# A change to a kernel

A Trainium2 kernel in Tile. Each change is traced through the code before it is run; then its result is given, and at the end why.

## The inputs

From the reference program:

~~~python
D_MODEL = 1024
BATCH = 1
SEQ = 1024
DEPTH = 1
FOX_HEADS = 8
FOX_HEAD_DIM = 128
FOX_WIDTH = FOX_HEADS * FOX_HEAD_DIM
FOX_BLOCK = 128
GDN_HEADS = 8
GDN_HEAD_K = 128
GDN_HEAD_V = 128
GDN_K_WIDTH = GDN_HEADS * GDN_HEAD_K
GDN_V_WIDTH = GDN_HEADS * GDN_HEAD_V
GDN_CONV = 4
GDN_CONV_CH = 2 * GDN_K_WIDTH + GDN_V_WIDTH
GDN_CHUNK = 64
D_FF = 2816
FFN_CONV = 3
EPS = 1e-6
IN_SIZES = (FOX_WIDTH, FOX_WIDTH, FOX_WIDTH, FOX_HEADS,
            GDN_K_WIDTH, GDN_K_WIDTH, GDN_V_WIDTH, GDN_HEADS, GDN_HEADS, GDN_V_WIDTH,
            D_MODEL, D_MODEL)
D_IN = sum(IN_SIZES)
kernel_name = "fox_gdn_parallel_hybrid_convffn"
_drawn_inputs = setup_inputs
def setup_inputs(seed: int = 0) -> dict:
    key = jax.random.key(seed)
    ks = jax.random.split(key, 20)
    L, D = DEPTH, D_MODEL
    nrm = jax.random.normal
    x = nrm(ks[0], (BATCH, SEQ, D), jnp.float32)
    norm_mix = 1.0 + 0.05 * nrm(ks[1], (L, D), jnp.float32)
    w_in = nrm(ks[2], (L, D, D_IN), jnp.float32) * D ** -0.5
    fox_f_bias = 3.0 + 0.5 * nrm(ks[3], (L, FOX_HEADS), jnp.float32)
    gdn_conv_w = nrm(ks[4], (L, GDN_CONV, GDN_CONV_CH), jnp.float32) * GDN_CONV ** -0.5
    gdn_a_log = jnp.log(jax.random.uniform(ks[5], (L, GDN_HEADS), jnp.float32, 1.0, 16.0))
    dt = jnp.exp(jax.random.uniform(ks[6], (L, GDN_HEADS), jnp.float32, math.log(1e-3), math.log(1e-1)))
    gdn_dt_bias = dt + jnp.log(-jnp.expm1(-dt))
    gdn_norm = 1.0 + 0.05 * nrm(ks[7], (L, GDN_HEAD_V), jnp.float32)
    w_branch_fox = nrm(ks[8], (L, FOX_WIDTH, D), jnp.float32) * FOX_WIDTH ** -0.5
    w_branch_gdn = nrm(ks[9], (L, GDN_V_WIDTH, D), jnp.float32) * GDN_V_WIDTH ** -0.5
    w_out = nrm(ks[10], (L, D, D), jnp.float32) * D ** -0.5
    norm_ffn = 1.0 + 0.05 * nrm(ks[11], (L, D), jnp.float32)
    w_up = nrm(ks[12], (L, D, 2 * D_FF), jnp.float32) * D ** -0.5
    ffn_conv_w = nrm(ks[13], (L, FFN_CONV, 2 * D_FF), jnp.float32) * FFN_CONV ** -0.5
    w_down = nrm(ks[14], (L, D_FF, D), jnp.float32) * D_FF ** -0.5
    norm_final = 1.0 + 0.05 * nrm(ks[15], (D,), jnp.float32)
    return {"x": x, "norm_mix": norm_mix, "w_in": w_in, "fox_f_bias": fox_f_bias,
            "gdn_conv_w": gdn_conv_w, "gdn_a_log": gdn_a_log, "gdn_dt_bias": gdn_dt_bias,
            "gdn_norm": gdn_norm, "w_branch_fox": w_branch_fox, "w_branch_gdn": w_branch_gdn,
            "w_out": w_out, "norm_ffn": norm_ffn, "w_up": w_up, "ffn_conv_w": ffn_conv_w,
            "w_down": w_down, "norm_final": norm_final}
def setup_inputs(seed=0):
    import zlib
    import numpy as np
    out = dict(_drawn_inputs(seed))
    spreads = {}
    factors = {'gdn_norm': 3.276}
    for name, (base, spread) in spreads.items():
        noise = np.random.default_rng([zlib.crc32(name.encode()), seed]).standard_normal(out[name].shape)
        drawn = base * np.exp(spread * noise) if base else spread * noise
        out[name] = __import__('jax').numpy.asarray(drawn.astype(out[name].dtype))
    for name, factor in factors.items():
        out[name] = (out[name] * factor).astype(out[name].dtype)
    return out
~~~

## The kernel

This version passes the check below. Parts that the changes do not touch are left out, as marked.

~~~python
from contextlib import ExitStack
import numpy as np
import concourse.bass as bass
import concourse.tile as tile
from concourse import mybir
from concourse.masks import make_identity
F32 = mybir.dt.float32
F32R = mybir.dt.float32r
AF = mybir.ActivationFunctionType
ALU = mybir.AluOpType
AX = mybir.AxisListType
PSUM = bass.MemoryType.PSUM
DRAM = bass.MemoryType.DRAM
P = 128
S = 1024
D = 1024
KD = D // P
NT = S // P
H = 8
NB = S // P
FF = 2816
KF = FF // P
EPS = 1e-6
NEG = -1e30
NVG = 4
VGW = 262
QSCALE = 128.0 ** -0.5
def take(gen, n):
    for _ in range(n):
        if next(gen, DONE) is DONE:
            return False
    return True
def run(gen):
    while True:
        try:
            next(gen)
        except StopIteration as e:
            return e.value
def finish(gen):
    for _ in gen:
        pass
DONE = object()
class Block:
    def __init__(self, tc, a, out, dbg=None):
        self.tc, self.nc, self.a, self.out, self.dbg = tc, tc.nc, a, out, dbg or {}
    def dump(self, name, ap):
        if name in self.dbg:
            self.nc.sync.dma_start(self.dbg[name], ap)
    def split(self, hi, lo, src, lo_eng=None):
        nc = self.nc
        nc.scalar.copy(hi, src)
        (lo_eng or nc.vector).tensor_tensor(lo, src, hi.bitcast(F32), ALU.subtract)
    def operand(self, src, lo_eng=None):
        oh = self.wt.tile([P, 512], F32R, tag="oh", bufs=4, name="oh")
        ol = self.wt.tile([P, 512], F32R, tag="ol", bufs=4, name="ol")
        self.split(oh, ol, src, lo_eng or self.nc.gpsimd)
        return oh, ol
    def wload(self, src):
        wr = self.st.tile([P, 1024], F32, tag="wr", bufs=3, name="wr")
        self.nc.sync.dma_start(wr, src)
        return wr
    def wsplit(self, src, lo_eng=None):
        wr = self.wload(src)
        return [self.operand(wr[:, 512 * i:512 * (i + 1)], lo_eng) for i in range(2)]
    def dense(self, src, ah, al):
        nc = self.nc
        w = self.wsplit(src)
        ps = self.mm.tile([P, 1024], F32, tag="mm2", bufs=2, name="mm")
        for k in range(KD):
            w_h, w_l = (t[:, (k % 4) * P:(k % 4 + 1) * P] for t in w[k // 4])
            for lhs, act, first, last in ((w_h, ah, True, False), (w_h, al, False, False), (w_l, ah, False, True)):
                for j in range(2):
                    sl = slice(j * 512, (j + 1) * 512)
                    nc.tensor.matmul(ps[:, sl], lhs, act[:, k, sl],
                                     start=(first and k == 0), stop=(last and k == KD - 1))
                    yield
        return ps
    def block_product(self, ps, w, b, first):
        (w_h, w_l), (b_h, b_l) = w, b
        for k in range(4):
            sl = slice(k * P, (k + 1) * P)
            for i, (lhs, rhs) in enumerate(((w_h, b_h), (w_h, b_l), (w_l, b_h))):
                self.nc.tensor.matmul(ps, lhs[:, sl], rhs[:, k, :], start=(first and k == 0 and i == 0),
                                      stop=(k == 3 and i == 2), skip_group_check=True)
                yield
    def bank(self):
        return self.mm.tile([P, 512], F32, tag="mm", bufs=6, name="mm")
    def strassen_lead(self, job, blk):
        w1 = self.wload(job[0])
        b, a = self.bank(), self.bank()
        yield from self.block_product(a, self.operand(w1[:, 0:512]), blk["11"], True)
        yield from self.block_product(b, self.operand(w1[:, 512:1024]), blk["21"], True)
        return b, a
    def strassen(self, jobs, blk, lead=(), pace=1):
        nc, sx = self.nc, self.sx
        v, g = nc.vector, nc.gpsimd
        product, bank = self.block_product, self.bank
        def comb(x, y, op):
            t = sx.tile([P, 512], F32, tag="ws", bufs=4, name="ws")
            v.tensor_tensor(t, x, y, op)
            return t
        def operands(i, job):
            w1, w2 = self.wload(job[0]), self.wload(job[1])
            a11, a12, a21, a22 = w1[:, 0:512], w1[:, 512:1024], w2[:, 0:512], w2[:, 512:1024]
            if i >= len(lead):
                yield self.operand(a11)
                yield self.operand(a12)
            s1 = comb(a21, a22, ALU.add)
            s2 = comb(s1, a11, ALU.subtract)
            s3 = comb(a11, a21, ALU.subtract)
            s4 = comb(a12, s2, ALU.subtract)
            for t in (s1, s2, s3, s4):
                yield self.operand(t)
            yield self.operand(a22)
        def lookahead(n):
            queue = []
            for i, job in enumerate(jobs):
                for o in operands(i, job):
                    queue.append(o)
                    if len(queue) > n:
                        yield queue.pop(0)
            yield from queue
        def temp(tag):
            return sx.tile([P, 512], F32, tag=tag, bufs=1, name=tag)
        left, right = slice(0, 512), slice(512, 1024)
        ops = lookahead(2)
        rest = []
        def advance():
            n = pace
            while n and rest:
                if next(rest[0], DONE) is DONE:
                    rest.pop(0)
                else:
                    n -= 1
        for i, (_, _, done) in enumerate(jobs):
            c1 = sx.tile([P, S], F32, tag="c", bufs=self.nc_, name="c1")
            if i < len(lead):
                b, a = lead[i]
            else:
                b, a = bank(), bank()
                yield from product(a, next(ops), blk["11"], True)
            p1 = temp("x1")
            nc.scalar.copy(p1, a)
            advance()
            if i >= len(lead):
                yield from product(b, next(ops), blk["21"], True)
            v.tensor_tensor(c1[:, left], b, p1, ALU.add)
            advance()
            c = bank()
            yield from product(c, next(ops), blk["t1"], True)
            advance()
            yield from product(a, next(ops), blk["t2"], False)
            u = temp("x2")
            nc.scalar.copy(u, a)
            c2 = sx.tile([P, S], F32, tag="c", bufs=self.nc_, name="c2")
            u5 = temp("x3")
            v.tensor_tensor(u5, c, u, ALU.add)
            advance()
            d, e = bank(), bank()
            yield from product(d, next(ops), blk["t3"], True)
            v.tensor_tensor(c2[:, right], d, u5, ALU.add)
            advance()
            yield from product(e, next(ops), blk["22"], True)
            v.tensor_tensor(c1[:, right], e, u5, ALU.add)
            rest.append(done(0, c1))
            advance()
            yield from product(d, next(ops), blk["t4"], False)
            v.tensor_tensor(c2[:, left], d, u, ALU.add)
            rest.append(done(1, c2))
            advance()
        for r in rest:
            finish(r)
    def blocks(self, pool, names):
        return {n: tuple(pool.tile([P, 4, 512], F32R, name=f"b{n}{x}") for x in "hl") for n in names}
    def block_sums(self, blk, x12, x22, sl, pool):
        v, g = self.nc.vector, self.nc.gpsimd
        def temp():
            return pool.tile([P, 4, P], F32, tag="tt", bufs=3, name="tt")
        def put(n, t):
            self.split(blk[n][0][:, :, sl], blk[n][1][:, :, sl], t, g)
        def part(n, i):
            return blk[n][i][:, :, sl].bitcast(F32)
        t1 = temp()
        v.tensor_tensor(t1, x12, part("11", 0), ALU.subtract)
        v.tensor_tensor(t1, t1, part("11", 1), ALU.subtract)
        t2 = temp()
        v.tensor_tensor(t2, x22, t1, ALU.subtract)
        put("t2", t2)
        put("t1", t1)
        t3 = temp()
        v.tensor_tensor(t3, x22, x12, ALU.subtract)
        put("t3", t3)
        t4 = temp()
        v.tensor_tensor(t4, part("21", 0), t2, ALU.subtract)
        v.tensor_tensor(t4, t4, part("21", 1), ALU.add)
        put("t4", t4)
    def small(self):
        return self.ms.tile([P, 512], F32, tag="ms", bufs=self.nms, name="ms")
    def rsqrt(self, out, x, mul, add):
        nc = self.nc
        nc.gpsimd.tensor_scalar(out, x, float(mul), float(add), op0=ALU.mult, op1=ALU.add)
        n = out.shape[-1]
        nh = self.nhalf[:, 0:1]
        if len(out.shape) == 3:
            nh = nh.unsqueeze(2).to_broadcast([out.shape[0], out.shape[1], n])
        elif n > 1:
            nh = nh.to_broadcast([out.shape[0], n])
        nc.gpsimd.tensor_tensor(out, out, nh, ALU.pow)
    def run(self):
        tc = self.tc
        def pool(stack, name, **kw):
            return stack.enter_context(tc.tile_pool(name=name, bufs=1, reuse_waits="tile", **kw))
        with ExitStack() as ctx:
            self.cp = ctx.enter_context(tc.tile_pool(name="const", bufs=1))
            self.dr = ctx.enter_context(tc.tile_pool(name="scratch", bufs=1, space=DRAM))
            self.constants()
            ctx.enter_context(tc.manual_schedule(engines={mybir.EngineType.PE}))
            psum, left, right = ExitStack(), ExitStack(), ExitStack()
            def banks(n, mm=False):
                psum.close()
                self.ms = pool(psum, "ps_ms", space=PSUM)
                self.nms = n
                if mm:
                    self.mm = pool(psum, "ps_mm", space=PSUM)
            banks(8)
            blk = self.blocks(pool(right, "hn", side="right"), ("11", "21", "22"))
            blk = self.head_in(blk, right)
            banks(2, True)
            self.st = pool(right, "stream", side="right")
            self.wt = pool(right, "weights", side="right")
            self.sx = pool(right, "sums", side="right")
            self.nc_ = 2
            self.project(blk, lambda: pool(left, "fox_in"))
            right.close()
            banks(3)
            self.st = pool(ctx, "stream2", side="right")
            so, sc = ExitStack(), ExitStack()
            self.so = pool(so, "so", side="right")
            self.mix(pool(left, "fox"), pool(sc, "scan", side="right"))
            sc.close()
            left.close()
            self.wt = pool(ctx, "weights2")
            banks(4, True)
            self.z = []
            for half in (1, 0):
                zs = ExitStack() if half == 0 else left
                zp = pool(zs, f"z{half}")
                self.z.insert(0, [zp.tile([P, 512], F32, name=f"z{half}{e}") for e in range(KD)])
            self.merge(so)
            banks(2, True)
            blk = self.blocks(pool(right, "hn2", side="right"), ("11", "21", "22"))
            jobs, lead = self.mix_out(blk, zs, lambda: pool(left, "hn2t"))
            self.sx = pool(left, "sums2")
            self.nc_ = 3
            self.ffn_up(pool(left, "up"), jobs, blk, lead)
            left.close()
            right.close()
            psum.close()
            self.mm = pool(psum, "ps_mm3", space=PSUM)
            self.ffn_down()
            psum.close()
    def constants(self):
        nc, a, cp = self.nc, self.a, self.cp
        self.ident = cp.tile([P, P], F32, name="ident")
        make_identity(nc, self.ident)
        self.ones = cp.tile([P, P], F32, name="ones")
        nc.gpsimd.memset(self.ones, 1.0)
        self.tri = cp.tile([P, P], F32, name="tri")
# ... lines 269 to 271 left out
        self.nhalf = cp.tile([P, 1], F32, name="nhalf")
        nc.gpsimd.memset(self.nhalf, -0.5)
        def load(name, shape, src):
            t = cp.tile(shape, F32, name=name)
            nc.scalar.dma_start(t, src)
            return t
# ... lines 278 to 286 left out
    def norm_rows(self, xt, pool, tag):
        nc = self.nc
        xn = pool.tile([P, D], F32, tag=tag + "n", bufs=2, name="nxn")
        ss = pool.tile([P, 1], F32, tag=tag + "s", bufs=2, name="nss")
        nc.scalar.activation(xn, xt, AF.Square, accum_out=ss)
        rs = pool.tile([P, 1], F32, tag=tag + "r", bufs=2, name="nrs")
        self.rsqrt(rs, ss, 1.0 / D, EPS)
        nc.vector.tensor_scalar(xn, xt, rs, None, op0=ALU.mult)
        return xn
    def head_in(self, blk, right):
        tc, nc, a = self.tc, self.nc, self.a
        self.vd = self.dr.tile([S, D], F32, name="vd")
        self.sm = self.cp.tile([P, NT, 24], F32, name="sm")
        with tc.tile_pool(name="hin", bufs=1) as pool, ExitStack() as px:
            xp = px.enter_context(tc.tile_pool(name="xin", bufs=1))
            blk = dict(blk, **self.blocks(pool, ("12",)))
            def part(k, t):
                hi, lo = blk[f"{k // 4 + 1}{t // 4 + 1}"]
                sl = slice(t % 4 * P, (t % 4 + 1) * P)
                return hi[:, k % 4, sl], lo[:, k % 4, sl]
            def wgroup(g, eng):
                wh = pool.tile([P, KD * VGW], F32R, tag="vwh", bufs=2, name="vwh")
                wl = pool.tile([P, KD * VGW], F32R, tag="vwl", bufs=2, name="vwl")
                for q in range(4):
                    sl = slice(q * 2 * VGW, (q + 1) * 2 * VGW)
                    wr = pool.tile([P, 2 * VGW], F32, tag="vwr", bufs=4, name="vwr")
                    nc.sync.dma_start(wr, a["w_tok"][g][:, sl])
                    self.split(wh[:, sl], wl[:, sl], wr, eng)
                return wh, wl
            def rows(g, t, wh, wl):
                ps = self.small()
                o = ps[:, 0:VGW]
                for k in range(KD):
                    w_h, w_l = wh[:, k * VGW:(k + 1) * VGW], wl[:, k * VGW:(k + 1) * VGW]
                    hi, lo = part(k, t)
                    nc.tensor.matmul(o, hi, w_h, start=(k == 0), stop=False)
                    nc.tensor.matmul(o, hi, w_l, start=False, stop=False)
                    nc.tensor.matmul(o, lo, w_h, start=False, stop=(k == KD - 1))
                ev = pool.tile([P, VGW], F32, tag="vev", bufs=3, name="vev")
                nc.scalar.copy(ev, o)
                lo = 0
                if g == 0:
                    nc.vector.tensor_copy(self.sm[:, t, :], ev[:, 0:24])
                    lo = 24
                c0 = g * VGW + lo - 24
                nc.sync.dma_start(self.vd[t * P:(t + 1) * P, c0:c0 + VGW - lo], ev[:, lo:VGW])
            def columns(xn, t):
                tsl = slice(t % 4 * P, (t % 4 + 1) * P)
                for g in range(2):
                    ps = self.small()
                    for j in range(4):
                        k = 4 * g + j
                        nc.tensor.transpose(ps[:, j * P:(j + 1) * P], xn[:, k * P:(k + 1) * P], self.ident)
                    tmp = xp.tile([P, 4, P], F32, tag="xt", bufs=2, name="ntmp")
                    nc.vector.tensor_tensor(tmp, ps.rearrange("p (k t) -> p k t", k=4),
                                            self.nm[:, 4 * g:4 * g + 4].unsqueeze(2).to_broadcast([P, 4, P]), ALU.mult)
                    hi, lo = blk[f"{g + 1}{t // 4 + 1}"]
                    self.split(hi[:, :, tsl], lo[:, :, tsl], tmp)
            def whole(n, sl):
                t = pool.tile([P, 4, P], F32, tag="tw", bufs=2, name="tw")
                hi, lo = blk[n]
                nc.gpsimd.tensor_tensor(t, hi[:, :, sl].bitcast(F32), lo[:, :, sl].bitcast(F32), ALU.add)
                return t
            for t in range(NT):
                xt = xp.tile([P, D], F32, tag="x", bufs=3, name="xt")
# ... lines 352 to 359 left out
            blk.update(self.blocks(right.enter_context(tc.tile_pool(name="hnt", bufs=1, side="right", reuse_waits="tile")),
# ... lines 361 to 371 left out
    def scalars(self):
        tc, nc = self.tc, self.nc
        cp = self.cp
        def tl(name, h=H):
            return cp.tile([P, h, NT], F32, name=name)
        sm = self.sm
        def col(i):
            return sm[:, :, 8 * i:8 * i + 8].rearrange("p t h -> p h t")
        def bc(x, h=H):
            return x.unsqueeze(2).to_broadcast([P, h, NT])
# ... lines 382 to 384 left out
        self.rows_d = self.dr.tile([2 * H * NT, P], F32, name="rows")
        with tc.tile_pool(name="scal", bufs=1) as pool:
            def tw(name):
                return pool.tile([P, 2 * H, NT], F32, name=name)
# ... lines 389 to 401 left out
            coef = pool.tile([P, 2 * H], F32, name="coef")
# ... lines 403 to 435 left out
            rT = pool.tile([P, P], F32, name="rT")
# ... lines 437 to 440 left out
    def row(self, pool, i, tag, bufs, tiles=slice(0, NT)):
        r = pool.tile([P, (tiles.stop - tiles.start) * P], F32, tag=tag, bufs=bufs, name=tag)
        self.nc.sync.dma_start(
            r, self.rows_d[i * NT + tiles.start:i * NT + tiles.stop, :].rearrange("t c -> (t c)").partition_broadcast(P))
        return r
    def project(self, blk, fox_pool):
        tc, nc, a = self.tc, self.nc, self.a
        dr, cp = self.dr, self.cp
        def spill(name, n=H):
            return [dr.tile([P, S], F32, name=f"{name}{h}") for h in range(n)]
# ... lines 451 to 454 left out
        rk, self.rq, self.brk, self.brk2, self.kbn = (
            cp.tile([P, H, NB], F32, name=n) for n in ("rk", "rq", "brk", "brk2", "kbn"))
        gs = ExitStack()
        pool = gs.enter_context(tc.tile_pool(name="gin", bufs=1, reuse_waits="tile"))
        halves = (slice(0, 512), slice(512, 1024))
        def tanh_half(src, sl, pool, tag):
            th = pool.tile([P, 512], F32, tag=tag, bufs=2 if tag == "th" else 4, name="th")
            nc.scalar.activation(th, src[:, sl], AF.Tanh, scale=0.5)
            return th
        def conv(i, h):
            def gen(_, c):
                w = self.cw[:, i * H + h]
                r = pool.tile([P, S], F32, tag="r", bufs=4, name="r")
                nc.scalar.activation(r, c, AF.Copy, scale=w[:, 3:4])
                yield
                for s in (1, 2, 3):
                    nc.vector.scalar_tensor_tensor(r[:, s:], c[:, :S - s], w[:, 3 - s:4 - s], r[:, s:],
                                                   op0=ALU.mult, op1=ALU.add)
                    yield
                th = [tanh_half(r, sl, pool, "th") for sl in halves]
                yield
                for t, sl in zip(th, halves):
                    nc.vector.scalar_tensor_tensor(r[:, sl], t, 1.0, r[:, sl], op0=ALU.add, op1=ALU.mult)
                tiles[i, h] = r
                if i == 2:
                    queue.append(products(h))
            return gen
        def spilled(dst):
            def gen(_, c):
                nc.sync.dma_start(dst, c)
                yield
            return gen
        def gate(e):
            def gen(_, c):
                nc.scalar.activation(c, c, AF.Tanh, scale=0.5)
                nc.sync.dma_start(self.gt_d[e], c)
                yield
            return gen
        def gz(h):
            def gen(_, c):
                th = [tanh_half(c, sl, self.sx, "ws") for sl in halves]
                yield
                for t, sl in zip(th, halves):
                    nc.vector.scalar_tensor_tensor(c[:, sl], t, 1.0, c[:, sl], op0=ALU.add, op1=ALU.mult)
                nc.sync.dma_start(self.gz_d[h], c)
            return gen
        def products(h):
# ... lines 502 to 504 left out
            def tok(src, g, dst, ssum):
# ... lines 506 to 509 left out
                if dst is not None:
                    t = pool.tile([P, 512], F32, tag="sp", bufs=4, name="sp")
                    nc.scalar.copy(t, ps)
                    nc.sync.dma_start(dst[h][:, halves[g]], t)
                if ssum is not None:
                    sq = pool.tile([P, P], F32, tag="sq", bufs=1, name="sq")
# ... lines 516 to 519 left out
            def decayed(g):
                eg = pool.tile([P, 512], F32, tag="eg", bufs=2, name="eg")
                nc.scalar.activation(eg, gr[g], AF.Exp)
                nc.gpsimd.tensor_tensor(eg, qT[:, halves[g]], eg, ALU.mult)
                nc.sync.dma_start(self.qd_d[h][:, halves[g]], eg)
            def decay(g):
                t = gr[g].rearrange("p (n c) -> p n c", n=4)
                nc.gpsimd.affine_select(out=t, in_=t, compare_op=ALU.is_ge, fill=NEG, base=0,
                                        pattern=[[0, 4], [1, P]], channel_multiplier=-1)
                for n in range(4):
                    nc.scalar.activation(t[:, n], t[:, n], AF.Exp, bias=self.ngc[:, h, 4 * g + n:4 * g + n + 1])
            def inner(src, dst):
                for g in range(2):
                    ps = self.small()
                    for j in range(4):
                        sl = slice((4 * g + j) * P, (4 * g + j + 1) * P)
                        nc.tensor.matmul(ps[:, j * P:(j + 1) * P], kT[:, sl], src[:, sl], start=True, stop=True)
                    t = pool.tile([P, 512], F32, tag="sp", bufs=4, name="sp")
                    nc.vector.tensor_tensor(t, ps, gr[g], ALU.mult)
                    nc.sync.dma_start(dst[h][:, halves[g]], t)
                    yield
            sums = [pool.tile([P, NB], F32, tag="ssum", bufs=2, name="ssum") for _ in range(2)]
# ... lines 542 to 558 left out
            yield
            yield from inner(kT, self.at_d)
            self.rsqrt(rk[:, h], sums[1], 1.0, 4 * EPS)
        def factors():
            v = nc.vector
            v.tensor_scalar(self.rq, self.rq, QSCALE, None, op0=ALU.mult)
            v.tensor_tensor(self.brk, self.beta, rk, ALU.mult)
            v.tensor_tensor(self.brk2, self.brk, rk, ALU.mult)
            v.scalar_tensor_tensor(self.kbn, self.brk2, -1.0, self.egc, op0=ALU.mult, op1=ALU.mult)
            v.tensor_scalar(self.brk, self.brk, 0.5, None, op0=ALU.mult)
        tiles, queue = {}, []
        chunks = [(a["w_gdn"][i * H + h], conv(i, h)) for h in range(H) for i in range(3)]
        for h in range(H):
            chunks += [(a["w_fox"][h], spilled(self.q_d[h])), (a["w_fox"][H + h], spilled(self.k_d[h]))]
        chunks += [(a["w_gate"][e], gate(e)) for e in range(2 * KD)]
        chunks += [(a["w_gz"][h], gz(h)) for h in range(H)]
        jobs = [(w1, w2, lambda i, c, d=(d1, d2): d[i](i, c))
                for (w1, d1), (w2, d2) in zip(chunks[::2], chunks[1::2])]
        heads, wait, inv, fox, left = 0, 50, None, None, len(jobs) * 84
        with ExitStack() as ix:
            for i, _ in enumerate(self.strassen(jobs, blk, pace=2)):
                left -= 1
                if heads < H:
                    if not queue:
                        wait = 50
                    elif wait:
                        wait -= 1
                    elif next(queue[0], DONE) is DONE:
                        queue.pop(0)
                        heads += 1
                        wait = 50
                    else:
                        wait = 7
                elif inv is None:
                    gs.close()
                    factors()
                    inv = self.inverse(ix.enter_context(tc.tile_pool(name="inv", bufs=1, reuse_waits="tile")))
                elif fox is None:
                    if i % 20 == 19 and not take(inv, 1):
                        ix.close()
                        fox = self.fox_first(fox_pool())
                elif left < 130 and left % 20 == 0:
                    take(fox, 1)
            finish(fox)
        self.dump("at0", self.at_d[0])
        self.dump("aq0", self.aq_d[0])
# ... lines 605 to 609 left out
    def inverse(self, ip):
        tc, nc, dr = self.tc, self.nc, self.dr
        Q = 64
        nt = ip.tile([P, Q, Q], F32, name="invn")
        y = ip.tile([P, Q, Q], F32, name="invy")
        br = ip.tile([P, Q], F32, name="invb")
        brt = ip.tile([Q, P], F32, name="invbt")
        self.br_d = dr.tile([Q, P], F32, name="brd")
        self.y_d = dr.tile([P, Q, Q], F32, name="yd")
        self.x_d = dr.tile([Q, Q, Q], F32, name="xd")
        self.brh = self.cp.tile([Q, H, NB], F32, name="brh")
# ... lines 621 to 643 left out
        for m in range(Q - 1):
            n, w = m + 1, Q - 1 - m
            cuts = (0, n) if n * w <= 512 else (0, n // 2, n)
            for i0, i1 in zip(cuts, cuts[1:]):
                tmp = ip.tile([P, 528], F32, tag="invt", bufs=1, name="invt")
# ... lines 649 to 661 left out
    def fox_raw(self, src):
        t = self.st.tile([P, S], F32, tag="wr", bufs=3, name="raw")
        self.nc.sync.dma_start(t, src)
        return t
    def fox_values(self, h):
        vr = self.st.tile([P, NT, P], F32, tag="wr", bufs=3, name="vr")
        self.nc.sync.dma_start(vr, self.vd[:, h * P:(h + 1) * P].rearrange("(t p) d -> p t d", p=P))
        return vr
    def fox_bias(self, h):
        nc = self.nc
        nc.sync.dma_start(self.cr, self.rows_d[(H + h) * NT:(H + h + 1) * NT, :].rearrange("t c -> (t c)")
                          .partition_broadcast(P))
        nc.gpsimd.affine_select(out=self.cd.rearrange("p (n c) -> p n c", n=NT),
                                in_=self.cr.rearrange("p (n c) -> p n c", n=NT),
                                compare_op=ALU.is_ge, fill=NEG, base=0, pattern=[[0, NT], [-1, P]],
                                channel_multiplier=1)
    def fox_query(self, q):
        self.nc.scalar.activation(self.qh, q, AF.Copy, scale=QSCALE)
        self.nc.vector.scalar_tensor_tensor(self.ql, q, QSCALE, self.qh.bitcast(F32), op0=ALU.mult, op1=ALU.subtract)
    def fox_first(self, pool):
        self.qh, self.ql, self.kh, self.kl = (pool.tile([P, S], F32R, name=n) for n in ("qh", "ql", "kh", "kl"))
        self.cr, self.cd = (pool.tile([P, S], F32, name=n) for n in ("cr", "cd"))
        self.vh, self.vl = (pool.tile([P, NT, P], F32R, name=n) for n in ("vh", "vl"))
        self.vf = pool.tile([P, 2, P], F32, name="vf")
# ... lines 686 to 694 left out
    def fox(self, pool):
        nc, a = self.nc, self.a
        if True:
            qh, ql, kh, kl, cr, cd, vh, vl, vf = (
                self.qh, self.ql, self.kh, self.kl, self.cr, self.cd, self.vh, self.vl, self.vf)
            def probs(t, pts):
# ... lines 701 to 703 left out
                p = pool.tile([P, n], F32, tag=f"p{t}", name=f"p{t}")
                mx = pool.tile([P, 4], F32, tag="mx", bufs=4, name="mx")
# ... lines 706 to 721 left out
                mm = pool.tile([P, 2], F32, tag="mm", bufs=4, name="mm")
# ... lines 723 to 727 left out
            def attend(h, half, pts):
                yps = self.ms.tile([P, 512], F32, tag="ya", bufs=1, name="ya")
                last = 4 * half + 3
                queue = []
                def product():
                    j, off, ops = queue.pop(0)
                    for i, (v, p) in enumerate(ops):
                        nc.tensor.matmul(yps[:, off:], v, p[:, off:] if j < last else p,
                                         start=(j == 0 and i == 0), stop=(j == last))
                for j in range(last + 1):
# ... lines 738 to 743 left out
                    if j < last:
                        ph = pool.tile([P, 512], F32R, tag="ph", bufs=3, name="ph")
                        pl = pool.tile([P, 512], F32R, tag="pl", bufs=3, name="pl")
                        self.split(ph[:, off:], pl[:, off:], tp[:, off:])
                        queue.append((j, off, ((vh[:, j, :], ph), (vh[:, j, :], pl), (vl[:, j, :], ph))))
                    else:
                        pf = pool.tile([P, P], F32, tag="pf", bufs=2, name="pf")
# ... lines 751 to 758 left out
                ye = pool.tile([P, 512], F32, tag="ye", bufs=1, name="ye")
# ... lines 760 to 782 left out
    def mix(self, fp, pool):
        tc, nc, a = self.tc, self.nc, self.a
        Q = 64
        self.yf_d, self.yg_d = ([self.dr.tile([P, S], F32, name=f"{n}{h}") for h in range(H)] for n in ("yfd", "ygd"))
        if True:
            def view(t):
                return t.rearrange("p (n c) -> p n c", n=NB)
            def prep(h):
                def ld(tag, src, bufs=3):
                    t = pool.tile([P, NB, P], F32, tag=tag, bufs=bufs, name=tag)
                    nc.sync.dma_start(t, view(src))
                    return t
                at = pool.tile([Q, NB, Q], F32, tag="sat", bufs=1, name="sat")
                nc.sync.dma_start(at, view(self.at_d[h])[0:Q, :, Q:P])
                x11 = pool.tile([Q, NB, Q], F32, tag="sx1", bufs=1, name="sx1")
                nc.sync.dma_start(x11, self.x_d[h * NB:(h + 1) * NB].rearrange("n m j -> m n j"))
                x22 = pool.tile([Q, NB, Q], F32, tag="sx2", bufs=1, name="sx2")
                y22 = self.y_d[Q + h * NB:Q + (h + 1) * NB].rearrange("n i c -> i n c")
                nc.sync.dma_start(x22, y22)
                xt = pool.tile([P, NB, P], F32, tag="sxt", bufs=3, name="sxt")
# ... lines 803 to 810 left out
                def bc(x, n=P):
                    return x[:, h, :].unsqueeze(2).to_broadcast([x.shape[0], NB, n])
# ... lines 813 to 818 left out
                u1 = pool.tile([Q, NB, Q], F32, tag="su1", bufs=1, name="su1")
# ... lines 820 to 828 left out
            def scan(h):
                xt, kt, kT, vb, aq, qd = ready.pop(h)
                o = self.so.tile([P, NB, P], F32, tag="so", bufs=3, name="so")
                sumo = self.so.tile([P, NB], F32, tag="sumo", bufs=3, name="sumo")
                st = None
                for n in range(NB):
                    us = self.ms.tile([P, 512], F32, tag="us", bufs=2, name="us")
                    r = vb[:, n, :]
                    if n:
                        nc.tensor.matmul(us[:, 0:P], kT[:, n, :], st, start=True, stop=True)
                        r = pool.tile([P, P], F32, tag="sr", bufs=4, name="sr")
# ... lines 840 to 843 left out
                    u = pool.tile([P, P], F32, tag="su", bufs=4, name="su")
                    nc.scalar.copy(u, us[:, P:2 * P])
                    op = self.ms.tile([P, 512], F32, tag="op", bufs=2, name="op")
# ... lines 847 to 849 left out
                    if n < NB - 1:
                        nc.tensor.matmul(us[:, 2 * P:3 * P], kt[:, n, :], u, start=True, stop=True)
                        s2 = pool.tile([P, P], F32, tag="ss", bufs=6, name="ss")
# ... lines 853 to 860 left out
                    jk = pool.tile([P, P], F32, tag="sjk", bufs=1, name="sjk")
# ... lines 862 to 864 left out
            def columns(h):
                o, sumo = outs.pop(h)
                gz = self.so.tile([P, S], F32, tag="sgz", bufs=1, name="sgz")
# ... lines 868 to 870 left out
                rs = self.so.tile([P, NB], F32, tag="srs", bufs=2, name="srs")
# ... lines 872 to 877 left out
                for g in range(2):
# ... lines 879 to 881 left out
                    y = self.so.tile([P, 512], F32, tag="yge", bufs=2, name="yge")
# ... lines 883 to 919 left out
    def merge(self, so):
        tc, nc, a = self.tc, self.nc, self.a
        with tc.tile_pool(name="br", bufs=1, reuse_waits="tile") as pool:
            def operands(br):
                parts = {}
                def get(k):
                    if k not in parts:
                        r = self.st.tile([P, S], F32, tag="wr", bufs=3, name="yr")
                        nc.sync.dma_start(r, (self.yf_d, self.yg_d)[br][k])
                        parts[k] = tuple(pool.tile([P, S], F32R, tag=n, bufs=KD + 1, name=n) for n in ("bh", "bl"))
                        self.split(*parts[k], r)
                    return parts[k]
                class Part:
                    def __init__(self, i):
                        self.i = i
                    def __getitem__(self, key):
                        return get(key[1])[self.i][:, key[2]]
                return Part(0), Part(1)
            for br in range(2):
                bh, bl = operands(br)
                for e in range(KD):
                    g = pool.tile([P, S], F32, tag="g", bufs=2, name="g")
# ... lines 942 to 956 left out
    def rows_product(self, ps, k, nk, w, yh, yl):
        nc = self.nc
        for i, o in enumerate(ps):
            tsl = slice(i * P, (i + 1) * P)
            for lhs, part, first, last in ((yh, 0, True, False), (yh, 1, False, False), (yl, 0, False, True)):
                for j in range(2):
                    nc.tensor.matmul(o[j], lhs[:, tsl], w[j][part],
                                     start=(first and k == 0), stop=(last and k == nk - 1))
            yield
    def mix_out(self, blk, z0, t_pool):
        tc, nc, a = self.tc, self.nc, self.a
        self.h_d = [self.dr.tile([P, D], F32, name=f"hd{t}") for t in range(NT)]
        halves = (slice(0, 512), slice(512, 1024))
        with tc.tile_pool(name="mo", bufs=1, side="right", reuse_waits="tile") as pool:
            def products(t0, n, ps):
                for k in range(KD):
                    w = self.wsplit(a["w_out"][k], nc.vector)
                    yh = pool.tile([P, 3 * P], F32R, tag="yh", bufs=2, name="yh")
                    yl = pool.tile([P, 3 * P], F32R, tag="yl", bufs=2, name="yl")
                    for c0, c1, src in ((t0, min(t0 + n, 4), self.z[0]), (max(t0, 4), t0 + n, self.z[1])):
                        if c0 < c1:
                            sl, zl = slice((c0 - t0) * P, (c1 - t0) * P), slice(c0 % 4 * P, (c0 % 4 + c1 - c0) * P)
                            self.split(yh[:, sl], yl[:, sl], src[k][:, zl])
                    yield from self.rows_product(ps, k, KD, w, yh, yl)
            def xload(t):
                xt = pool.tile([P, D], F32, tag="xr", bufs=3, name="xr")
                nc.sync.dma_start(xt, a["x"][t * P:(t + 1) * P, :])
                return xt
            def transposed(xn, g):
                ps = self.small()
                for j in range(4):
                    k = 4 * g + j
                    nc.tensor.transpose(ps[:, j * P:(j + 1) * P], xn[:, k * P:(k + 1) * P], self.ident)
                tmp = pool.tile([P, 4, P], F32, tag="nt", bufs=2, name="ntmp")
                nc.vector.tensor_tensor(tmp, ps.rearrange("p (k t) -> p k t", k=4),
                                        self.nf[:, 4 * g:4 * g + 4].unsqueeze(2).to_broadcast([P, 4, P]), ALU.mult)
                return tmp
            def rows(t, ps, ht):
                for j, sl in enumerate(halves):
                    nc.vector.scalar_tensor_tensor(ht[:, sl], ps[j], 0.5, ht[:, sl], op0=ALU.mult, op1=ALU.add)
                nc.sync.dma_start(self.h_d[t], ht)
                xn = self.norm_rows(ht, pool, "h")
                tsl = slice(t % 4 * P, (t % 4 + 1) * P)
                def put(n, tmp):
                    self.split(blk[n][0][:, :, tsl], blk[n][1][:, :, tsl], tmp)
                def steps():
                    if t < 4:
                        for g in range(2):
                            put(("11", "21")[g], transposed(xn, g))
                            yield
                    else:
                        x12, x22 = transposed(xn, 0), transposed(xn, 1)
                        yield
                        put("22", x22)
                        self.block_sums(blk, x12, x22, tsl, pool)
                        yield
                return steps()
            rest = []
            for t0, n in ((0, 3), (3, 3), (6, 2)):
                ps = [[self.bank() for _ in range(2)] for _ in range(n)]
                xs = [xload(t0 + i) for i in range(n)]
                for i, _ in enumerate(products(t0, n, ps)):
                    if i >= 3 and i % 2 and rest:
                        if next(rest[0], DONE) is DONE:
                            rest.pop(0)
                for r in rest:
                    finish(r)
                if t0 == 3:
                    z0.close()
                    blk.update(self.blocks(t_pool(), ("t1", "t2", "t3", "t4")))
                rest = [rows(t0 + i, ps[i], xs[i]) for i in range(n)]
            jobs = [(a["w_up"][2 * f], a["w_up"][2 * f + 1]) for f in range(KF)]
            lead = []
            def ahead():
                for f in range(3):
                    lead.append((yield from self.strassen_lead(jobs[f], blk)))
            first = ahead()
            take(first, 30)
            for r in rest:
                take(r, 1)
                take(first, 10)
                finish(r)
            finish(first)
            return jobs, lead
    def ffn_up(self, pool, jobs, blk, lead):
        nc = self.nc
        fw = self.fw
        self.hid_d = [[self.dr.tile([P, 512], F32, name=f"hid{k}_{j}") for k in range(KF)] for j in range(2)]
        def done(f):
            acc = []
            def conv(i, c):
                w = fw[:, 2 * f + i]
                t = pool.tile([P, S], F32, tag="fa", bufs=4, name="fa")
                acc.append(t)
                nc.scalar.activation(t, c, AF.Copy, scale=w[:, 2:3])
                yield
                for s in (1, 2):
                    nc.vector.scalar_tensor_tensor(t[:, s:], c[:, :S - s], w[:, 2 - s:3 - s], t[:, s:],
                                                   op0=ALU.mult, op1=ALU.add)
                    yield
                if i == 0:
                    nc.scalar.activation(t, t, AF.Silu)
                else:
                    nc.vector.tensor_tensor(t, acc[0], t, ALU.mult)
                    for j in range(2):
                        nc.sync.dma_start(self.hid_d[j][f], t[:, j * 512:(j + 1) * 512])
            return conv
        finish(self.strassen([(*job, done(f)) for f, job in enumerate(jobs)], blk, lead))
    def ffn_down(self):
        tc, nc, a = self.tc, self.nc, self.a
        with tc.tile_pool(name="down", bufs=1, reuse_waits="tile") as pool:
            nfin = pool.tile([P, D], F32, name="nfin")
            nc.scalar.dma_start(nfin, a["norm_final"].partition_broadcast(P))
            for t0 in (0, 4):
                ps = [[self.mm.tile([P, 512], F32, tag="mm", bufs=8, name="mm") for _ in range(2)] for _ in range(4)]
                for k in range(KF):
                    w = self.wsplit(a["w_down"][k])
                    hr = pool.tile([P, 512], F32, tag="hr", bufs=4, name="hr")
                    nc.sync.dma_start(hr, self.hid_d[t0 // 4][k])
                    yh = pool.tile([P, 512], F32R, tag="yh", bufs=3, name="yh")
                    yl = pool.tile([P, 512], F32R, tag="yl", bufs=3, name="yl")
                    self.split(yh, yl, hr)
                    finish(self.rows_product(ps, k, KF, w, yh, yl))
                for i in range(4):
                    t = t0 + i
                    ht = pool.tile([P, D], F32, tag="ht", bufs=4, name="ht")
# ... lines 1083 to 1086 left out
                    sq = pool.tile([P, D], F32, tag="osq", bufs=1, name="osq")
                    ss = pool.tile([P, 1], F32, tag="oss", bufs=2, name="oss")
                    nc.scalar.activation(sq, ht, AF.Square, accum_out=ss)
                    rs = pool.tile([P, 1], F32, tag="ors", bufs=2, name="ors")
                    self.rsqrt(rs, ss, 1.0 / D, EPS)
                    ot = pool.tile([P, D], F32, tag="ot", bufs=2, name="ot")
# ... lines 1093 to 1099 left out
    def chunks(m):
        k, n = m.shape[0] // P, m.shape[1] // P
        return m.reshape(k, P, n, P).transpose(2, 1, 0, 3).reshape(n, P, k * P)
# ... lines 1103 to 1128 left out
def kernel(**inputs):
# ... lines 1130 to 1133 left out
    for name, v in layout(inputs).items():
        arrays[f"in_{name}_dram"] = v
        aps[name] = nc.dram_tensor(f"in_{name}_dram", v.shape, mybir.dt.from_np(v.dtype), kind="ExternalInput").ap()
    out = nc.dram_tensor("out_0_dram", (S, D), F32, kind="ExternalOutput").ap()
# ... lines 1138 to 1142 left out
~~~

## The check

Each version is built for the chip and then run in the instruction-level simulator with its race detector on. The run must end, and the outputs must be finite and agree with the reference within bounds. A version can fail by a data race, a semaphore race, a deadlock, NaN or inf, wrong values, a read of memory that it has not written, or a refusal by the build. The simulator fills memory that was never written with NaN and refuses most reads of bytes that still belong to an earlier tile. Tile gives a tile its slot at its first write; tiles of one tag take their slots in the order in which the code first writes them, while other ready work may be reordered; a deadlock over slots is found when the kernel is built. The race detector takes semaphore waits and drains, with what follows from them, as order. Queue order serves between TensorE's matmuls and transposes, except in the row-tile case below; on another engine it does not order a compute instruction's write after an earlier compute instruction's read, whatever the distance. It also counts as data races, when nothing orders them, two engines on one PSUM bank and 32-partition quadrant, reads included; two matmuls from different row tiles of one tiling mode into one bank and quadrant; and two Pool instructions in which different Q7 cores both read or both write the same 16 partitions, the cores being counted from each operand's start partition. A wait on an engine's compute instruction covers its earlier compute instructions. Most reads of SBUF or PSUM bytes last written under another tensor's name are refused, padding included.

## Change 1, to the kernel above

~~~diff
--- before.py
+++ after.py
@@ -109,9 +109,8 @@
             s2 = comb(s1, a11, ALU.subtract)
             s3 = comb(a11, a21, ALU.subtract)
             s4 = comb(a12, s2, ALU.subtract)
-            for t in (s1, s2, s3, s4):
+            for t in (s3, s1, s2, a22, s4):
                 yield self.operand(t)
-            yield self.operand(a22)
         def lookahead(n):
             queue = []
             for i, job in enumerate(jobs):
@@ -146,27 +145,30 @@
                 yield from product(b, next(ops), blk["21"], True)
             v.tensor_tensor(c1[:, left], b, p1, ALU.add)
             advance()
+            d = bank()
+            yield from product(d, next(ops), blk["t3"], True)
+            p7 = temp("x1")
+            nc.scalar.copy(p7, d)
+            advance()
             c = bank()
             yield from product(c, next(ops), blk["t1"], True)
             advance()
             yield from product(a, next(ops), blk["t2"], False)
             u = temp("x2")
             nc.scalar.copy(u, a)
-            c2 = sx.tile([P, S], F32, tag="c", bufs=self.nc_, name="c2")
             u5 = temp("x3")
             v.tensor_tensor(u5, c, u, ALU.add)
-            advance()
-            d, e = bank(), bank()
-            yield from product(d, next(ops), blk["t3"], True)
-            v.tensor_tensor(c2[:, right], d, u5, ALU.add)
-            advance()
-            yield from product(e, next(ops), blk["22"], True)
-            v.tensor_tensor(c1[:, right], e, u5, ALU.add)
-            rest.append(done(0, c1))
+            c2 = sx.tile([P, S], F32, tag="c", bufs=self.nc_, name="c2")
+            v.tensor_tensor(c2[:, right], p7, u5, ALU.add)
             advance()
             yield from product(d, next(ops), blk["t4"], False)
             v.tensor_tensor(c2[:, left], d, u, ALU.add)
             rest.append(done(1, c2))
+            advance()
+            e = bank()
+            yield from product(e, next(ops), blk["22"], True)
+            v.tensor_tensor(c1[:, right], e, u5, ALU.add)
+            rest.append(done(0, c1))
             advance()
         for r in rest:
             finish(r)
@@ -476,7 +478,7 @@
                 for t, sl in zip(th, halves):
                     nc.vector.scalar_tensor_tensor(r[:, sl], t, 1.0, r[:, sl], op0=ALU.add, op1=ALU.mult)
                 tiles[i, h] = r
-                if i == 2:
+                if all((j, h) in tiles for j in range(3)):
                     queue.append(products(h))
             return gen
         def spilled(dst):
@@ -574,19 +576,19 @@
         chunks += [(a["w_gz"][h], gz(h)) for h in range(H)]
         jobs = [(w1, w2, lambda i, c, d=(d1, d2): d[i](i, c))
                 for (w1, d1), (w2, d2) in zip(chunks[::2], chunks[1::2])]
-        heads, wait, inv, fox, left = 0, 50, None, None, len(jobs) * 84
+        heads, wait, inv, fox, left = 0, 36, None, None, len(jobs) * 84
         with ExitStack() as ix:
-            for i, _ in enumerate(self.strassen(jobs, blk, pace=2)):
+            for i, _ in enumerate(self.strassen(jobs, blk, pace=3)):
                 left -= 1
                 if heads < H:
                     if not queue:
-                        wait = 50
+                        wait = 36
                     elif wait:
                         wait -= 1
                     elif next(queue[0], DONE) is DONE:
                         queue.pop(0)
                         heads += 1
-                        wait = 50
+                        wait = 36
                     else:
                         wait = 7
                 elif inv is None:
@@ -1043,11 +1045,10 @@
         fw = self.fw
         self.hid_d = [[self.dr.tile([P, 512], F32, name=f"hid{k}_{j}") for k in range(KF)] for j in range(2)]
         def done(f):
-            acc = []
+            acc = {}
             def conv(i, c):
                 w = fw[:, 2 * f + i]
-                t = pool.tile([P, S], F32, tag="fa", bufs=4, name="fa")
-                acc.append(t)
+                t = acc[i] = pool.tile([P, S], F32, tag="fa", bufs=4, name="fa")
                 nc.scalar.activation(t, c, AF.Copy, scale=w[:, 2:3])
                 yield
                 for s in (1, 2):
@@ -1056,8 +1057,7 @@
                     yield
                 if i == 0:
                     nc.scalar.activation(t, t, AF.Silu)
-                else:
-                    nc.vector.tensor_tensor(t, acc[0], t, ALU.mult)
+                    nc.vector.tensor_tensor(t, t, acc[1], ALU.mult)
                     for j in range(2):
                         nc.sync.dma_start(self.hid_d[j][f], t[:, j * 512:(j + 1) * 512])
             return conv
~~~

### Trace

1. Hunks in order.
   - `operands`: the yield order becomes s3, s1, s2, a22, s4; tags `ws` (4), `oh`/`ol` (4), `wr` (3).
   - `strassen`: `d` with t3 moves ahead of `c`; a new copy `p7` goes into tag `x1` (1 slot); `e` with 22 comes last; c2 is finished before c1. Tags `mm` (6 banks), `x1`, `x2`, `x3`, `c`.
   - `conv` in `project`: queues `products(h)` when all three tiles exist; tag `r` (4).
   - `project` loop: wait 50 becomes 36, pace 2 becomes 3.
   - `ffn_up`: `acc` becomes a dict, and the multiply moves to i == 0; tag `fa` (4).

2. Do operands and blocks still pair up? The consumers are a×11, b×21, d×t3, c×t1, a×t2, d×t4, e×22. The yields are a11, a12, s3, s1, s2, a22, s4, so t3 gets s3, t1 gets s1, t2 gets s2, t4 gets a22 and 22 gets s4. The old pairing was the same: s1 t1, s2 t2, s3 t3, s4 22, a22 t4. With a lead, a11 and a12 are skipped on both sides. This closes at `for t in (s3, s1, s2, a22, s4)`.

3. Is the value of c2[right] kept? `nc.scalar.copy(p7, d)` reads d after t3 and before t4. t4 is issued with `first` False, so it adds onto set bits in d's bank. The Trainium skill's PSUM page allows a synchronised read of a partial sum in mid group, and the `start=True` matmuls on c and e clear only their own banks. p7 + u5 equals the old d + u5. ScalarE may read PSUM and write SBUF fp32.

4. `x1`, one slot: p1 is written from a and read by `v.tensor_tensor(c1[:, left], b, p1, ALU.add)`; p7 then takes the slot and holds it until `v.tensor_tensor(c2[:, right], p7, u5, ALU.add)`; next comes p1 of the following job. So p1 of job 1 requires u5 of job 0, hence c of job 0. That is a new link to keep.

5. Tag `c` in `project`, 2 slots, pace 3. c2's conv gets 3 steps at the sixth advance and 2 at the seventh, after which c1's conv gets 1. In the next job, advance one gives c1's conv steps 2 to 4, its last reads of c. The next `c1[:, left]` write is emitted after that advance, so the old reads precede it. In `ffn_up`, 3 slots and pace 1, c1's three reads fall at advances two, three and four of the next job, before that job's c2[right]. No cycle here.

6. Products timing: conv(2,0) ends at advance two of job 2, the third tile of head 0, and `all(...)` is true once per head. The yields inside `products` are partly left out, so the exact finish of each head cannot be counted. The r writes run (1,0), (0,0), (0,1), (2,0), (2,1)…; the fifth waits for head 0, whose emission now begins about 36 yields after queueing instead of 50, so earlier. Head 1 is queued at job 3 yield 24, before the old yield 48. Nothing printed turns this into a stall.

7. `ffn_up` multiply: rest holds c2's conv before c1's, so `acc[1]` and its taps are emitted before `nc.vector.tensor_tensor(t, t, acc[1], ALU.mult)`. Silu stays on i = 0. The product is unchanged, and two live `fa` tiles per job fit four slots.

8. Banks in `project`, no lead: per job, first writes are a, b, d, c, e. When c starts, a, b, d may be live, b is freed by c1[left], and 6 slots are ample. When e starts, a and c are freed through u and u5. This closes for the first, a middle and the last job of that phase.

9. Banks in `ffn_up` with leads: is there a bank for both d and c? In `mix_out`, `for f in range(3)` calls `strassen_lead`, and each call does `b, a = self.bank(), self.bank()`. The tag is `mm` with `bufs=6`, in the pool opened by `banks(2, True)` and not closed until after `ffn_up`. Live on entry to job 0 are a0, b0, a1, b1, a2, b2: all 6.

10. Old job 0: c1[left] frees b0, c takes it, t2 on a0 follows, u frees a0, and d takes that. One free bank was enough before t2.

11. New job 0: p1 copies a0 and c1[left] reads b0, so b0 is free. `d = bank()` with t3 takes it. Next, `c = bank()` with t1 needs another before t2 has run. Which of the six can be released?
   - a0: still needed by `product(a, next(ops), blk["t2"], False)`, later on TensorE, whose order is fixed by `tc.manual_schedule(engines={mybir.EngineType.PE})`.
   - d (in b0's slot): still needed by t4, later still.
   - a1, a2: needed by t2 of jobs 1 and 2, later on TensorE.
   - b1: freed by job 1's c1[left], which reads job 1's p1. That p1 needs `x1`, held by job 0's p7 until c2[right], which needs u5, which reads c.
   - b2: the same, one job further.

12. Can reordering on ScalarE or VectorE help? Moving job 1's p1 early does not, since `x1` has bufs=1 and its first writes go in code order: p1, p7, then job 1's p1. If p7 has not yet been written, job 1's p1 still stands behind it. No transpose or other tag lends a bank: `ms` is a separate pool holding its own 2 banks. Every release waits on c, and c waits on a release: a closed cycle, in every schedule, at job 0 of the first FFN trip.

13. A rotating slot rule would be worse: d would need a0 itself. Either way the first-write order of the `mm` tag cannot be met.

14. Weighing: the algebra, the conv order and the `c` slots hold, and the `products` pacing is only partly visible. The certain fault is the seventh and eighth `mm` bank wanted with three leads open and only b0 released before t2. The slot deadlock should be found while building, before any data fault could show.

Verdict before the run: it deadlocks (chance of passing: 4 in 100).

### Result

The version deadlocked.

~~~text
DeadlockException: Deadlock detected!
Tile mm_14140 (needed by I-14145, InstMatmult from kernel.py::83) is waiting for a slot of tag 'mm' (without tag= or offset=, a tile's tag is its name) of pool 'ps_mm' (bufs=6); all of that tag's slots are held by mm_13873, mm_13908, mm_13909, mm_13992, mm_13993, mm_14101.
Tile oh_14191 (needed by I-14193, InstTensorCopy from kernel.py::51) is waiting for a slot of tag 'oh' (without tag= or offset=, a tile's tag is its name) of pool 'weights2' (bufs=4); all of that tag's slots are held by oh_14118, oh_14122, oh_14141, oh_14157.
Tile x1_14230 (needed by I-14231, InstTensorCopy from kernel.py::142) is waiting for a slot of tag 'x1' (without tag= or offset=, a tile's tag is its name) of pool 'sums2' (bufs=1); all of that tag's slots are held by x1_14138.
Tile wr_14421 (needed by I-14422, InstDMACopy from kernel.py::60) is waiting for a slot of tag 'wr' (without tag= or offset=, a tile's tag is its name) of pool 'stream2' (bufs=3); all of that tag's slots are held by wr_14181, wr_14300, wr_14302.
Tile ws_14304 (needed by I-14305, InstTensorTensor from kernel.py::100) is waiting for a slot of tag 'ws' (without tag= or offset=, a tile's tag is its name) of pool 'sums2' (bufs=4); all of that tag's slots are held by ws_14183, ws_14185, ws_14187, ws_14189.
If the tiles on a line above must be live at the same time, raise bufs= for their tag or give some of them another tag.
  line 1138, in kernel: with tile.TileContext(nc) as tc:
~~~

## Trying a fix

Step 11 found this: the first line's mm_14140 fits c of job 0, its six holders fit the remaining lead banks plus d, and x1_14138 fits p7. With the new product order a repair must leave two free banks before t2; opening two leads supplies them and keeps that order.

~~~diff
--- before.py
+++ after.py
@@ -1031,5 +1031,5 @@
             lead = []
             def ahead():
-                for f in range(3):
+                for f in range(2):
                     lead.append((yield from self.strassen_lead(jobs[f], blk)))
             first = ahead()
~~~

Two leads hold four of six banks, so d and c of job 0 fit before t2; job 1 then finds job 0's banks released through u, u5 and the sums. Job 2 yields a11 and a12 itself, because both sides test len(lead). The 48 lead steps may end inside a take, which is harmless. The remaining risk is a fault in the new order that this deadlock hid, such as one over wr, ws or oh. Chance of passing: 87 in 100.

The patched version passed the check.

The run confirms that four lead banks let job 0 get d and c, and no fault in `wr`, `ws` or `oh` showed behind the deadlock; the patched version was not run on a chip. The patch cures the fault and keeps the new product order and the pacing. It gives up the third lead, so job 2's first two products are no longer issued ahead of job 0. No hunk was tested alone.

## Why change 1 failed

A PSUM bank stays taken until its last reader or its last accumulating matmul, and the first writes of tag `mm` go in code order, so the free banks have to be counted at each of them. The rule comes from Tile's slot order together with the fixed TensorE order. Before the change the leads needed only one free bank before t2: c took b0's slot, and a0 was free before `d, e = bank(), bank()`. That margin of one protected three open leads.

On a chip. The build stops while the instructions are being ordered, so no program exists and nothing reaches a chip.

The trace in hindsight. Step 11 decided it, resting on the six held banks of step 9, and step 12 closed the way out by reordering.

Step 6 rested on the left-out `products`. The patched version keeps those lines unchanged and passed, so the pacing held there. Step 13 guessed at another slot rule, which was not run.

To carry over. When a change opens an accumulator bank earlier in a loop whose first jobs start with banks already held, count the tag's free slots at each first write that comes before the matmul and the read that free the next one, and check that single-slot temporaries do not block the other releases.
